# Two-block network: state-space mixer, cross-attention, product-key experts, gated recurrence

A Trainium2 kernel in Tile, and a series of changes to it. Each change is traced through the code, then its result is given.

The kernel runs a first block (convolution and state-space mixing, cross-attention, product-key experts) and then a second, modulated block over 256 tokens. Most weights stream in through `raw_load` and are split by `split` into a high and a low fp32r part, and each product with a split weight is three matmuls accumulated in PSUM tiles from the pools `mm` and `tp`. While the first block computes, calls of `ada()` build the 48 modulation columns of `adaf` for the second block, four columns per call and one call behind the matmuls. In the expert stage `route` picks the top keys and gate weights, `place` spreads the weights over the expert grid with one-hot matmuls, and the `peer_v` loop accumulates the result in the four `yb` tiles. Semaphores and slot waits follow from the recorded reads and writes of each tile.

## The inputs

The reference program's inputs, by name, type and shape:

~~~text
x: float32 [1, 256, 1024]
mem: float32 [1, 256, 1024]
positions: int32 [1, 256]
norm_mix_g: float32 [1, 1024]
w_in: float32 [1, 1024, 9060]
conv_w: float32 [1, 4, 1, 3072]
conv_b: float32 [1, 3072]
dt_bias: float32 [1, 32]
a_log: float32 [1, 32]
d_skip: float32 [1, 32]
ssd_norm_g: float32 [1, 2048]
w_attn_branch: float32 [1, 1024, 1024]
w_ssd_branch: float32 [1, 2048, 1024]
w_out: float32 [1, 1024, 1024]
norm_cross_g: float32 [1, 1024]
norm_mem_g: float32 [1, 1024]
w_cross_q: float32 [1, 1024, 1024]
w_cross_kv: float32 [1, 1024, 2048]
w_cross_out: float32 [1, 1024, 1024]
norm_ffn_g: float32 [1, 1024]
w_peer_q: float32 [1, 1024, 2048]
peer_sub_keys: float32 [1, 8, 2, 128, 128]
peer_u: float32 [1, 16384, 1024]
peer_v: float32 [1, 16384, 1024]
norm_final_g: float32 [1024]
c_2: float32 [1, 1024]
ctx_2: float32 [1, 256, 1024]
c_ctx_2: float32 [1024]
w_ada_2: float32 [1, 1024, 6144]
b_ada_2: float32 [1, 6144]
norm_mix_2: float32 [1, 1024]
norm_ffn_2: float32 [1, 1024]
w_in_2: float32 [1, 1024, 3584]
lb_logits_fwd_2: float32 [1, 512]
lb_logits_bwd_2: float32 [1, 512]
hg_norm_2: float32 [1, 512]
sgu_norm_g_2: float32 [1, 512]
sgu_norm_b_2: float32 [1, 512]
w_spatial_2: float32 [1, 4, 128, 128]
b_spatial_2: float32 [1, 4, 128]
w_out_2: float32 [1, 1024, 1024]
w_up_2: float32 [1, 1024, 5632]
conv_w_2: float32 [1, 3, 3, 2816]
conv_b_2: float32 [1, 2816]
w_down_2: float32 [1, 2816, 1024]
norm_final_2: float32 [1024]
~~~

## The kernel

This version passes the check below. Parts that the changes do not touch are left out, as marked.

~~~python
from contextlib import ExitStack
import concourse.bass as bass
import concourse.tile as tile
from concourse import mybir
from concourse._compat import with_exitstack
F32 = mybir.dt.float32
F32R = mybir.dt.float32r
BF = mybir.dt.bfloat16
HF = mybir.dt.float16
I32 = mybir.dt.int32
U32 = mybir.dt.uint32
AF = mybir.ActivationFunctionType
ALU = mybir.AluOpType
AX = mybir.AxisListType
PSUM = bass.MemoryType.PSUM
EPS = 1e-6
GSC = 16384.0
NEG = -3.0e38
TAKEN = -3.39e38
TAKEN_LIM = -3.2e38
VEC = {}
_o = 0
for _n, _w in (
    ("norm_mix_g", 8), ("conv_w", 96), ("conv_b", 24), ("ssd_norm_g", 16), ("norm_cross_g", 8),
    ("norm_mem_g", 8), ("norm_ffn_g", 8), ("c_2", 8), ("c_ctx_2", 8), ("b_ada_2", 48),
    ("norm_mix_2", 8), ("norm_ffn_2", 8), ("hg_norm_2", 4), ("conv_w_2", 198), ("conv_b_2", 22),
    ("b_spatial_2", 4),
):
    VEC[_n] = (_o, _w)
    _o += _w
NVEC = _o
VEC_A = (0, VEC["norm_ffn_2"][0])
VEC_C = (VEC["norm_mix_2"][0], NVEC)
ROW = {}
_o = 0
for _n, _w in (
    ("dt_bias", 32), ("a_log", 32), ("d_skip", 32), ("inv", 24), ("norm_final_g", 1024),
    ("norm_final_2", 1024), ("sgu_norm_g_2", 512), ("sgu_norm_b_2", 512),
):
    ROW[_n] = (_o, _w)
    _o += _w
NROW = _o
C_GT, C_LE, C_GE, C_LT, C_ONE = (i * 128 for i in range(5))
NCST = 5 * 128
LEVELS = (1, 2, 4, 8, 16, 32, 64)
@with_exitstack
def block_kernel(ctx, tc, I, out, dbg=None, stop=None):
    nc = tc.nc
    V, S, G, PE = nc.vector, nc.scalar, nc.gpsimd, nc.tensor
    KC = 8
    def dump(name, ap):
        if dbg is not None and name in dbg:
            if ap.dtype != dbg[name].dtype:
                ap = ap.bitcast(dbg[name].dtype)
            nc.sync.dma_start(dbg[name], ap)
    const = ctx.enter_context(tc.tile_pool(name="const", bufs=1))
    stream = ctx.enter_context(tc.tile_pool(name="stream", bufs=2))
    xf = ctx.enter_context(tc.tile_pool(name="xf", bufs=1))
    tmp = [None]
    t2b = [5]
    t4b = [3]
    mm = ctx.enter_context(tc.tile_pool(name="mm", bufs=4, space=PSUM))
    tp = ctx.enter_context(tc.tile_pool(name="tp", bufs=4, space=PSUM))
    dram = ctx.enter_context(tc.tile_pool(name="dram", bufs=1, space=bass.MemoryType.DRAM))
    def T4(name="t4", dt=F32, shape=(128, 1024)):
        return tmp[0].tile(list(shape), dt, name=name, tag="t4", bufs=t4b[0])
    def T2(name="t2", dt=F32, shape=(128, 512)):
        return tmp[0].tile(list(shape), dt, name=name, tag="t2", bufs=t2b[0])
    def T1(name="t1", dt=F32, shape=(128, 256)):
        return tmp[0].tile(list(shape), dt, name=name, tag="t1", bufs=3)
    def SM(shape, name, dt=F32, bufs=2):
        return tmp[0].tile(list(shape), dt, name=name, tag=name, bufs=bufs)
    def PM(name="pm"):
        return mm.tile([128, 512], F32, name=name, tag="mm")
    def PT(name="pt"):
        return tp.tile([128, 512], F32, name=name, tag="tp")
    ident = const.tile([128, 128], F32, name="ident")
    nc.sync.dma_start(ident, I["ident"])
    nhalf = const.tile([128, 8], F32, name="nhalf")
    V.memset(nhalf, -0.5)
    env = {}
    def cs(o):
        return env["cst"][:, o:o + 128]
    def vc(n):
        o, w = VEC[n]
        return env["vec"][:, o - env["v0"]:o - env["v0"] + w]
    def load_consts(pool, rng):
        env["cst"] = pool.tile([128, NCST], F32, name="cst", tag="cst", bufs=1)
        env["vec"] = pool.tile([128, rng[1] - rng[0]], F32, name="vec", tag="vec", bufs=1)
        env["v0"] = rng[0]
        nc.sync.dma_start(env["vec"], I["vec"][:, rng[0]:rng[1]])
        nc.sync.dma_start(env["cst"], I["cst"])
    def row(n):
        o, w = ROW[n]
        return I["rows"][0:1, o:o + w].to_broadcast([128, w])
    lo_turn = [0]
    lo_pat = ["v"]
    def lo_sub(o, a, b):
        pat = lo_pat[0]
        e = pat[lo_turn[0] % len(pat)]
        lo_turn[0] += 1
        (V if e == "v" else G).tensor_sub(o, a, b)
    def split(src, shape):
        wh = stream.tile(list(shape), F32R, name="wh", tag="wh", bufs=4)
        wl = stream.tile(list(shape), F32R, name="wl", tag="wl", bufs=4)
        S.copy(wh, src)
        lo_sub(wl, src, wh)
        return wh, wl
    def raw_load(src, shape):
        r = stream.tile(list(shape), F32, name="raw", tag="raw", bufs=3)
        nc.sync.dma_start(r, src)
        return r
    def wchunks(wd):
        KQ = wd.shape[0]
        n = wd.shape[3]
        for kq in range(KQ):
            r = raw_load(wd[kq], [128, 4, n])
            for j in range(4):
                wh, wl = split(r[:, j], [128, n])
                yield kq * 4 + j, wh, wl, KQ * 4
    def proj_t(wd, x, evac):
        n = wd.shape[3]
        pb = [PM(), PM()]
        for k, wh, wl, nk in wchunks(wd):
            hi, lo = x(k)
            for t in range(2):
                o = pb[t][:, 0:n]
                ts = slice(t * 128, t * 128 + 128)
                PE.matmul(o, hi[:, ts], wh, start=k == 0, stop=False)
                PE.matmul(o, hi[:, ts], wl, start=False, stop=False)
                PE.matmul(o, lo[:, ts], wh, start=False, stop=k == nk - 1)
        for t in range(2):
            evac(t, pb[t][:, 0:n])
    def mm_f(wd, x, pool):
        pb = [pool(), pool()]
        for k, wh, wl, nk in wchunks(wd):
            hi, lo = x(k)
            for b in range(4):
                o = pb[b // 2][:, (b % 2) * 256:(b % 2) * 256 + 256]
                ns = slice(b * 128, b * 128 + 128)
                PE.matmul(o, wh[:, ns], hi, start=k == 0 and b % 2 == 0, stop=False)
                PE.matmul(o, wh[:, ns], lo, start=False, stop=False)
                PE.matmul(o, wl[:, ns], hi, start=False, stop=k == nk - 1 and b % 2 == 1)
        return [q.rearrange("p (b t) -> p b t", b=2) for q in pb]
    def proj_f(wd, x, evac):
        for i, q in enumerate(mm_f(wd, x, PM)):
            evac(i, q)
    def pair(t):
        hi, lo = t
        return lambda k: (hi[:, k], lo[:, k])
# ... lines 151 to 191 left out
    def norm_fm(src, pool, tags, gain, bias=None, name=""):
        rs = rstd([[src[:, t]] for t in range(2)], 1024, name)
        xn = []
        for t in range(2):
            x = T4("xn")
            V.tensor_scalar(x, src[:, t], rs[:, t:t + 1], None, op0=ALU.mult)
            xn.append(x)
        hi = pool.tile([128, 8, 256], F32R, name=tags[0], tag=tags[0])
        lo = pool.tile([128, 8, 256], F32R, name=tags[1], tag=tags[1])
        to_fm(lambda tt, k: xn[tt][:, k * 128:k * 128 + 128], lambda k: hi[:, k], lambda k: lo[:, k],
              8, gain, bias)
        return hi, lo
    def softmax(lg, n, w, nm="sx"):
        mx = SM([128, n], nm + "m", bufs=3)
        sm = SM([128, n], nm + "s", bufs=3)
        V.tensor_reduce(mx, lg, axis=AX.X, op=ALU.max, negate=True)
        for i in range(n):
            S.activation(lg[:, i], lg[:, i], AF.Exp, bias=mx[:, i:i + 1], accum_out=sm[:, i:i + 1])
        V.reciprocal(sm, sm)
        V.tensor_tensor(lg, lg, sm[:, :, None].to_broadcast([128, n, w]), op=ALU.mult)
    h0d = dram.tile([128, 2, 512], F32, name="h0d")
    def silu2(o, x, th, xs=None):
        S.activation(th, x, AF.Tanh, scale=0.5)
        V.scalar_tensor_tensor(o, th, 1.0, x if xs is None else xs, op0=ALU.add, op1=ALU.mult)
    adaf = const.tile([128, 48, 2], F32, name="adaf")
    hd = dram.tile([128, 2, 1024], F32, name="hd")
    with ExitStack() as pa:
        tmp[0] = pa.enter_context(tc.tile_pool(name="tA", bufs=2))
        A = pa.enter_context(tc.tile_pool(name="A", bufs=1))
        def B8(name, shape=(128, 8, 256), dt=F32):
            return A.tile(list(shape), dt, name=name, tag="b8", bufs=11)
        h = A.tile([128, 2, 1024], F32, name="h")
# ... lines 224 to 227 left out
        rowA = A.tile([128, 120], F32, name="rowA")
        nc.sync.dma_start(rowA, I["rows"][0:1, 0:120].to_broadcast([128, 120]))
        posi = A.tile([128, 2], I32, name="posi")
        nc.sync.dma_start(posi, I["positions"].rearrange("o (t p) -> p (o t)", p=128),
                          allow_slow_non_contiguous=True)
        cmask = A.tile([128, 2, 256], F32, name="cmask")
# ... lines 234 to 238 left out
        posf = A.tile([128, 2], F32, name="posf")
        V.tensor_copy(posf, posi)
        ang = A.tile([128, 2, 24], F32, name="ang")
        for t in range(2):
            V.tensor_scalar(ang[:, t], inv, posf[:, t:t + 1], None, op0=ALU.mult)
        kk_ = A.tile([128, 2, 24], F32, name="kk_")
        sin = A.tile([128, 2, 24], F32, name="sin")
        cos = A.tile([128, 2, 24], F32, name="cos")
# ... lines 247 to 256 left out
        def rope(v, nh, half, o):
            c = cos[:, :, None, o:o + half].to_broadcast([128, 2, nh, half])
            s = sin[:, :, None, o:o + half].to_broadcast([128, 2, nh, half])
            x1, x2 = v[:, :, :, 0:half], v[:, :, :, half:2 * half]
            ts = [T1("rp").rearrange("p (a b c) -> p a b c", a=2, b=8)[:, :, 0:nh, 0:half] for _ in range(3)]
            V.tensor_tensor(ts[0], x1, s, op=ALU.mult)
            V.tensor_tensor(ts[1], x2, s, op=ALU.mult)
            V.tensor_tensor(x1, x1, c, op=ALU.mult)
            V.tensor_tensor(x2, x2, c, op=ALU.mult)
            V.tensor_tensor(x1, x1, ts[1], op=ALU.subtract)
            V.tensor_tensor(x2, x2, ts[0], op=ALU.add)
        small = A.tile([128, 2, 356], F32, name="small")
        proj_t(I["w_in_s"][0], xa, lambda t, p: S.copy(small[:, t], p))
        kvt = A.tile([128, 2, 512], F32, name="kvt")
# ... lines 271 to 277 left out
        iT = A.tile([64, 5, 256], F32, name="iT")
# ... lines 279 to 286 left out
        iw = A.tile([128, 2, 4], F32, name="iw")
        V.tensor_scalar(iw, small[:, :, 320:324], 0.5, None, op0=ALU.mult)
        msk = A.tile([128, 2, 256], F32, name="msk")
# ... lines 290 to 314 left out
        kT = A.tile([128, 2, 256], F32, name="kT")
# ... lines 316 to 361 left out
        cs2 = A.tile([128, 8, 32], F32, name="cs2")
        V.memset(cs2, 0.0)
        ct2 = A.tile([128, 16], F32, name="ct2")
# ... lines 365 to 367 left out
        ada_st = [0, None]
        def ada():
            g, prev = ada_st
            if g < 12:
                p = PT()
                for kq in range(2):
                    r = raw_load(I["w_ada_2"][g, kq], [128, 4, 512])
                    for j in range(4):
                        PE.matmul(p[32 * j:32 * j + 32, :], cs2[:, kq * 4 + j], r[:, j], start=kq == 0, stop=kq == 1,
                                  tile_position=(0, 32 * j))
                ar = T2("ar")
                S.copy(ar, p)
                ada_st[0], ada_st[1] = g + 1, ar
            else:
                ada_st[1] = None
            if prev is not None:
                q = PT()
                for b in range(4):
                    PE.transpose(q[:, b * 128:b * 128 + 128], prev[:, b * 128:b * 128 + 128], ident)
                ab = adaf[:, g * 4 - 4:g * 4]
                V.tensor_reduce(ab, q.rearrange("p (b j c) -> p b c j", b=4, c=32)[:, :, 0:2], axis=AX.X, op=ALU.add)
                V.tensor_tensor(ab, ab, vc("b_ada_2")[:, g * 4 - 4:g * 4, None].to_broadcast([128, 4, 2]), op=ALU.add)
# ... lines 390 to 394 left out
        bmt = A.tile([128, 512], F32, name="bmt")
# ... lines 396 to 423 left out
        for g in (4, 5, 0, 1, 2, 3):
            proj_f(I["w_in"][3 + g], xa, conv_evac(g))
            ada()
        dump("xs0", xs[0])
        dump("bc", bc)
        dt = A.tile([128, 2, 32], F32, name="dt")
        adt = A.tile([128, 2, 32], F32, name="adt")
        eg = A.tile([128, 2, 32], F32, name="eg")
        ax = A.tile([128, 2, 32], F32, name="ax")
        za = A.tile([128, 2, 32], F32, name="za")
        zb = A.tile([128, 2, 32], F32, name="zb")
        def b2(a):
            return a[:, None, :].to_broadcast([128, 2, 32])
# ... lines 437 to 450 left out
        aneg = A.tile([128, 32], F32, name="aneg")
# ... lines 452 to 454 left out
        def hb(a, n=64):
            return a[:, :, None].to_broadcast([128, 32, n])
        def xv(a):
            return a.rearrange("p (h c) -> p h c", c=64)
# ... lines 459 to 482 left out
                              start=True, stop=True)
                    S.copy(st[:, g * 512:g * 512 + 512], q)
            for g in range(4):
                u = T4("u").rearrange("p (h l) -> p h l", h=8)
                V.tensor_tensor(u, cs(C_LE)[:, None, :].to_broadcast([128, 8, 128]),
                                adt[:, c, g * 8:g * 8 + 8, None].to_broadcast([128, 8, 128]), op=ALU.mult)
                for hf in range(2):
                    q = PT()
                    uh = u[:, hf * 4:hf * 4 + 4]
                    PE.matmul(q, cs(C_GT), uh, start=True, stop=True)
                    S.activation(uh, q.rearrange("p (h l) -> p h l", h=4), AF.Exp)
                V.tensor_tensor(u, u, cbm[:, None, g * 128:g * 128 + 128].to_broadcast([128, 8, 128]), op=ALU.mult)
                y = PT()
                for j in range(8):
                    hh = g * 8 + j
                    PE.matmul(y[:, j * 64:j * 64 + 64], u[:, j], xd[:, hh * 64:hh * 64 + 64],
                              start=True, stop=True)
                xg = xs[c][:, g * 512:g * 512 + 512]
                V.tensor_tensor(xg, xg, y, op=ALU.add)
                if c == 1:
                    q = PT()
                    PE.matmul(q, bc[:, 4 + g, 128:256], st[:, g * 512:g * 512 + 512], start=True, stop=True)
                    yo = T2("yo")
                    V.tensor_tensor(xv(yo), xv(q), eg[:, 1, g * 8:g * 8 + 8, None].to_broadcast([128, 8, 64]),
                                    op=ALU.mult)
                    V.tensor_tensor(xg, xg, yo, op=ALU.add)
        dump("y1", xs[1])
        z = [B8(f"z{t}", (128, 2048)) for t in range(2)]
        for g in range(4):
            def zf(t, p, g=g):
                zs = z[t][:, g * 512:g * 512 + 512]
                silu2(zs, p, zs)
                xg = xs[t][:, g * 512:g * 512 + 512]
                V.tensor_tensor(xg, xg, zs, op=ALU.mult)
            proj_t(I["w_in"][9 + g], xa, zf)
            ada()
        mk = B8("mk")
        mv = B8("mv", (128, 2, 1024))
        with ExitStack() as pmem:
            mt = B8("mt", (128, 2, 1024))
            mr = I["mem"].rearrange("o (t p) d -> p (o t) d", p=128)
            nc.sync.dma_start(mt, mr)
            rs = rstd([[mt[:, t]] for t in range(2)], 1024, "mem")
            for t in range(2):
                V.tensor_scalar(mt[:, t], mt[:, t], rs[:, t:t + 1], None, op0=ALU.mult)
            mh, ml = B8("mh", dt=F32R), B8("ml", dt=F32R)
            to_fm(lambda tt, k: mt[:, tt, k * 128:k * 128 + 128], lambda k: mh[:, k], lambda k: ml[:, k], 8,
                  lambda k: vc("norm_mem_g")[:, k:k + 1])
            xm = pair((mh, ml))
            for g in range(2):
                proj_f(I["w_cross_kv"][g], xm,
                       lambda i, p, g=g: S.copy(mk[:, g * 4 + i * 2:g * 4 + i * 2 + 2], p))
                ada()
            for g in range(2):
                proj_t(I["w_cross_kv"][2 + g], xm,
                       lambda t, p, g=g: S.copy(mv[:, t, g * 512:g * 512 + 512], p))
                ada()
        gc = A.tile([128, 8], F32, name="gc")
        V.scalar_tensor_tensor(gc, adaf[:, 8:16, 1], 1.0, vc("norm_mix_2"), op0=ALU.add, op1=ALU.mult)
        ct = B8("ct", (128, 2, 1024))
        nc.sync.dma_start(ct, I["ctx"].rearrange("o (t p) d -> p (o t) d", p=128))
        rs = rstd([[ct[:, t]] for t in range(2)], 1024, "ctx")
        for t in range(2):
            V.tensor_scalar(ct[:, t], ct[:, t], rs[:, t:t + 1], None, op0=ALU.mult)
        ch, cl = B8("ch", dt=F32R), B8("cl", dt=F32R)
        to_fm(lambda tt, k: ct[:, tt, k * 128:k * 128 + 128], lambda k: ch[:, k], lambda k: cl[:, k], 8,
              lambda k: gc[:, k:k + 1], lambda k: adaf[:, k, 1:2])
        cv = B8("cv8", (128, 2, 512))
        zer = A.tile([128, 256], BF, name="zer")
        V.memset(zer, 0.0)
        ckt = B8("ckt", (128, 4, 512))
        for d in range(2):
            ck = T4("ck", shape=(128, 4, 256))
            cd = T4("cd", shape=(128, 4, 256))
            V.memset(cd[:, :, 0:1] if d else cd[:, :, 255:256], 1.0)
            def cf(i, p, d=d, ck=ck, cd=cd):
                th = T2("cth", shape=(128, 2, 256))
                S.activation(th, p, AF.Tanh, scale=0.5)
                hs = slice(i * 2, i * 2 + 2)
                V.tensor_scalar(ck[:, hs], th, -0.5, 0.5, op0=ALU.mult, op1=ALU.add)
                dst, src = (cd[:, hs, 1:256], th[:, :, 0:255]) if d else (cd[:, hs, 0:255], th[:, :, 1:256])
                V.tensor_scalar(dst, src, 0.5, 0.5, op0=ALU.mult, op1=ALU.add)
            proj_f(I["w_in_2"][d], pair((ch, cl)), cf)
            for hh in range(4):
                ch_ = cd[:, hh] if d else cd[:, hh, ::-1]
                V.tensor_tensor_scan(ch_, ch_, zer, 1.0, ALU.mult, ALU.add)
            V.tensor_tensor(ck, ck, cd, op=ALU.mult)
            for t in range(2):
                q = PT()
                for hh in range(4):
                    PE.transpose(q[:, hh * 128:hh * 128 + 128], ck[:, hh, t * 128:t * 128 + 128], ident)
                S.copy(ckt[:, d * 2 + t], q)
        proj_t(I["w_in_2"][2], pair((ch, cl)), lambda t, p: S.copy(cv[:, t], p))
        for d in range(2):
            p = PT()
            for hh in range(4):
                hs = slice(hh * 128, hh * 128 + 128)
                for t in range(2):
                    PE.matmul(p[:, hs], ckt[:, d * 2 + t, hs], cv[:, t, hs], start=t == 0, stop=t == 1)
            hc = T2("hc")
            S.copy(hc, p)
            nc.sync.dma_start(h0d[:, d], hc)
        dump("adaf", adaf)
        rs = rstd([[xs[t][:, 0:1024], xs[t][:, 1024:2048]] for t in range(2)], 2048, "ssd", half=True)
        for t in range(2):
# ... lines 588 to 594 left out
        for g in range(2):
            def gate(i, p, dst):
                S.activation(dst[:, i * 2:i * 2 + 2], p, AF.Tanh, scale=0.5)
            def br0(i, p, gt):
                o = gm[:, g * 4 + i * 2:g * 4 + i * 2 + 2]
                V.scalar_tensor_tensor(o, gt[:, i * 2:i * 2 + 2], 1.0, p, op0=ALU.add, op1=ALU.mult)
            def br1(i, p, gt):
                sl = slice(g * 4 + i * 2, g * 4 + i * 2 + 2)
                t = gt[:, i * 2:i * 2 + 2]
                V.scalar_tensor_tensor(t, t, 1.0, p, op0=ALU.add, op1=ALU.mult)
                V.tensor_tensor(gm[:, sl], gm[:, sl], t, op=ALU.add)
                S.mul(gh[:, sl], gm[:, sl], 0.5)
                V.scalar_tensor_tensor(gl[:, sl], gm[:, sl], 0.5, gh[:, sl].bitcast(F32), op0=ALU.mult, op1=ALU.subtract)
            g0 = T4("g0").rearrange("p (b t) -> p b t", b=4)
# ... lines 609 to 614 left out
        def add_h(g):
            def f(t, p):
                hs = h[:, t, g * 512:g * 512 + 512]
                V.tensor_tensor(hs, hs, p, op=ALU.add)
            return f
        for g in range(2):
            proj_t(I["w_out"][g], pair((gh, gl)), add_h(g))
        dump("h1", h)
        xt = norm_fm(h, xf, ("xhi", "xlo"), lambda k: vc("norm_cross_g")[:, k:k + 1])
        qx = B8("qx")
        for g in range(2):
            proj_f(I["w_cross_q"][g], pair(xt),
                   lambda i, p, g=g: S.copy(qx[:, g * 4 + i * 2:g * 4 + i * 2 + 2], p))
        oh, ol = B8("oh", dt=F32R), B8("ol", dt=F32R)
        for hh in range(4):
            pT = T4("pT").rearrange("p (m t) -> p m t", m=2)[:, :, 0:256]
            p = PT()
            pv = p.rearrange("p (t m) -> p t m", t=2)
            for t in range(2):
                for j in range(2):
                    PE.matmul(pv[:, t], qx[:, 2 * hh + j, t * 128:t * 128 + 128], mk[:, 2 * hh + j],
                              start=j == 0, stop=j == 1)
            lg = T2("lg")
            lv = lg.rearrange("p (t m) -> p t m", t=2)
            V.tensor_scalar(lv, pv, 1.0 / 16, None, op0=ALU.mult)
            softmax(lv, 2, 256)
            q = PT()
            qv = q.rearrange("p (m t) -> p m t", m=2)
            for m in range(2):
                for t in range(2):
                    PE.transpose(qv[:, m, t * 128:t * 128 + 128], lv[:, t, m * 128:m * 128 + 128], ident)
            S.copy(pT, qv)
            po = PT()
            ov = po.rearrange("p (b t) -> p b t", b=2)
            for j in range(2):
                b = 2 * hh + j
                for m in range(2):
                    PE.matmul(ov[:, j], mv[:, m, b * 128:b * 128 + 128], pT[:, m], start=m == 0, stop=m == 1)
            S.copy(oh[:, 2 * hh:2 * hh + 2], ov)
            V.tensor_sub(ol[:, 2 * hh:2 * hh + 2], ov, oh[:, 2 * hh:2 * hh + 2])
        for g in range(2):
            proj_t(I["w_cross_out"][g], pair((oh, ol)), add_h(g))
        dump("h2", h)
        xt = norm_fm(h, xf, ("xhi", "xlo"), lambda k: vc("norm_ffn_g")[:, k:k + 1])
        nc.sync.dma_start(hd, h)
    if stop == "A":
        return
    NB = 40
    N1, N2 = 2 * NB, 128 - 2 * NB
    with ExitStack() as pp:
        E = pp.enter_context(tc.tile_pool(name="E", bufs=2))
        X1P = pp.enter_context(tc.tile_pool(name="X1P", bufs=1))
        x1 = X1P.tile([128, N1, 256], F32, name="x1")
        eab = X1P.tile([128, 2, 256], HF, name="eab")
        gwb = X1P.tile([128, 2, 256], HF, name="gwb")
        iorep = X1P.tile([128, 128, 8], HF, name="iorep")
        def u_pair(bp, pool):
            r = raw_load(I["peer_u"][bp], [128, 2, 8, 128])
            p = pool()
            hi, lo = xt
            for i in range(2):
                o = p[:, i * 256:i * 256 + 256]
                for k in range(8):
                    if k % 4 == 0:
                        wh, wl = split(r[:, i, k:k + 4], [128, 4, 128])
                    PE.matmul(o, wh[:, k % 4], hi[:, k], start=k == 0 and i == 0, stop=False)
                    PE.matmul(o, wh[:, k % 4], lo[:, k], start=False, stop=False)
                    PE.matmul(o, wl[:, k % 4], hi[:, k], start=False, stop=k == 7 and i == 1)
            return p
        def pre(n):
            p = u_pair(n, PM)
            S.activation(x1[:, 2 * n:2 * n + 2], p.rearrange("p (b t) -> p b t", b=2), AF.Gelu)
        npre = 0
        with ExitStack() as pr:
            R = pr.enter_context(tc.tile_pool(name="R", bufs=2))
            iota = R.tile([128, 128], F32, name="iota", bufs=1)
            nc.sync.dma_start(iota, I["iota"])
            V.tensor_copy(iorep, iota[:, :, None].to_broadcast([128, 128, 8]))
            iob = iorep[:, 0:16, 0]
            sc_ = [R.tile([128, 2048], F32, name=f"s{t}", bufs=1) for t in range(2)]
            def qry(g):
                sk = R.tile([128, 512], F32, name="sk")
                nc.sync.dma_start(sk, I["sub_keys"][:, g * 512:g * 512 + 512])
                qf = R.tile([128, 4, 256], F32, name="qf", bufs=1)
                def f(i, p):
                    S.copy(qf[:, i * 2:i * 2 + 2], p)
                    if i == 0:
                        return
                    for t in range(2):
                        q = PT()
                        for j in range(4):
                            PE.matmul(q[:, j * 128:j * 128 + 128], qf[:, j, t * 128:t * 128 + 128],
                                      sk[:, j * 128:j * 128 + 128], start=True, stop=True)
                        S.copy(sc_[t][:, g * 512:g * 512 + 512], q)
                return f
            def top16(src, vals, idxs):
                V.max(vals[:, 0:8], src)
                V.max_index(idxs[:, 0:8], vals[:, 0:8], src)
                V.match_replace(src, vals[:, 0:8], src, TAKEN)
                V.max(vals[:, 8:16], src)
                V.max_index(idxs[:, 8:16], vals[:, 8:16], src)
            def route(t):
                val = R.tile([128, 16, 16], F32, name="val")
                idx = R.tile([128, 16, 16], U32, name="idx")
                for hp in range(16):
                    top16(sc_[t][:, hp * 128:hp * 128 + 128], val[:, hp], idx[:, hp])
                    if hp % 4 == 3:
                        yield
                idf = R.tile([128, 16, 16], HF, name="idf")
                V.tensor_copy(idf, idx)
                cand = R.tile([128, 8, 16, 16], F32, name="cand", bufs=1)
                eq = R.tile([128, 8, 16, 16], HF, name="eq", bufs=1)
                vv = val.rearrange("p (h two) k -> p h two k", two=2)
                iv = idf.rearrange("p (h two) k -> p h two k", two=2)
                B4 = [128, 8, 16, 16]
                V.tensor_tensor(cand, vv[:, :, 0, :, None].to_broadcast(B4),
                                vv[:, :, 1, None, :].to_broadcast(B4), op=ALU.add)
                yield
                top = R.tile([128, 8, 16], F32, name="top")
                ci = R.tile([128, 8, 16], U32, name="ci")
                for hh in range(8):
                    top16(cand[:, hh].rearrange("p a b -> p (a b)"), top[:, hh], ci[:, hh])
                    if hh % 2:
                        yield
                ee = R.tile([128, 3, 128], F32, name="ee")
                for w in range(2):
                    cu = R.tile([128, 8, 16], U32, name="cu", bufs=1)
                    if w == 0:
                        V.tensor_single_scalar(cu, ci, 4, op=ALU.logical_shift_right)
                    else:
                        V.tensor_single_scalar(cu, ci, 15, op=ALU.bitwise_and)
                    cf_ = R.tile([128, 8, 16], HF, name="cf", bufs=1)
                    V.tensor_copy(cf_, cu)
                    V.tensor_tensor(eq, cf_[:, :, :, None].to_broadcast(B4),
                                    iob[:, None, None].to_broadcast(B4), op=ALU.is_equal)
                    V.tensor_tensor(eq, eq, iv[:, :, w, None, :].to_broadcast(B4), op=ALU.mult)
                    V.tensor_reduce(ee[:, w].rearrange("p (h k) -> p h k", h=8), eq, axis=AX.X, op=ALU.add)
                    yield
                gw = ee[:, 2].rearrange("p (h k) -> p h k", h=8)
                V.tensor_tensor(gw, top, top[:, :, 0:1].to_broadcast([128, 8, 16]), op=ALU.subtract)
                S.activation(gw, gw, AF.Exp)
                gs = R.tile([128, 8], F32, name="gs")
                V.tensor_reduce(gs, gw, axis=AX.X, op=ALU.add)
                V.reciprocal(gs, gs)
                V.tensor_tensor(gw, gw, gs[:, :, None].to_broadcast([128, 8, 16]), op=ALU.mult)
                q = PT()
                for w in range(3):
                    PE.transpose(q[:, w * 128:w * 128 + 128], ee[:, w], ident)
                ts = slice(t * 128, t * 128 + 128)
                S.copy(eab[:, :, ts], q[:, 0:256].rearrange("p (w t) -> p w t", w=2))
                gr = R.tile([128, 128], F32, name="gr", bufs=1)
                S.mul(gr, q[:, 256:384], GSC)
                for i in range(2):
                    V.tensor_copy(gwb[:, i, ts], gr)
                    if i < 1:
                        V.tensor_tensor(gr, gr, gwb[:, i, ts], op=ALU.subtract)
                yield
            for g in range(4):
                proj_f(I["w_peer_q"][g], pair(xt), qry(g))
            lo_pat[0] = "p"
            for t in range(2):
                for n_, _ in enumerate(route(t)):
                    if n_ % 4:
                        pre(npre)
                        npre += 1
        lo_pat[0] = "v"
        X2P = pp.enter_context(tc.tile_pool(name="X2P", bufs=1))
        x2e = X2P.tile([128, N2, 256], F32, name="x2e")
        def place(t0, b0, nb, evac):
            oa = E.tile([128, 128, 8], HF, name="oa")
            oe = E.tile([128, N1, 8], HF, name="oe")[:, 0:nb]
            ob = E.tile([128, 2, N1, 8], HF, name="ob")[:, :, 0:nb]
            t8 = slice(t0, t0 + 8)
            V.tensor_tensor(oa, iorep, eab[:, 0, None, t8].to_broadcast([128, 128, 8]), op=ALU.is_equal)
            V.tensor_tensor(oe, iorep[:, b0:b0 + nb], eab[:, 1, None, t8].to_broadcast([128, nb, 8]), op=ALU.is_equal)
            for i in range(2):
                V.tensor_tensor(ob[:, i], oe, gwb[:, i, None, t8].to_broadcast([128, nb, 8]), op=ALU.mult)
            per = 512 // nb
            for j0 in range(0, 8, per):
                q = PT()
                jn = min(per, 8 - j0)
                for j in range(jn):
                    for i in range(2):
                        PE.matmul(q[:, j * nb:j * nb + nb], oa[:, :, j0 + j], ob[:, i, :, j0 + j],
                                  start=i == 0, stop=i == 1)
                evac(q[:, 0:jn * nb].rearrange("p (t b) -> p b t", b=nb), slice(t0 + j0, t0 + j0 + jn))
        ng = 0
        n0 = npre
        for n in range(n0, NB):
            pre(n)
            while ng * (NB - n0) < 32 * (n + 1 - n0):
                place(8 * ng, N1, N2, lambda q, ts: S.mul(x2e[:, :, ts], q, 1.0 / GSC))
                ng += 1
        yb = [PM(f"y{i}") for i in range(4)]
        order = list(range(NB, 64)) + list(range(NB))
        ng = 0
        M1 = 64 - NB
        pu = {0: u_pair(order[0], PT)}
        for n, bp in enumerate(order):
            if n + 1 < M1:
                pu[n + 1] = u_pair(order[n + 1], PT)
            p = pu.pop(n, None)
            r = raw_load(I["peer_v"][bp], [128, 2, 1024])
            for i in range(2):
                if bp >= NB:
                    w = E.tile([128, 256], F32, name="w")
                    S.activation(w, p[:, i * 256:i * 256 + 256], AF.Gelu)
                    V.tensor_tensor(w, w, x2e[:, 2 * bp + i - N1], op=ALU.mult)
                else:
                    w = x1[:, 2 * bp + i]
                ah_ = E.tile([128, 256], F32R, name="ah_")
                al_ = E.tile([128, 256], F32R, name="al_")
                S.copy(ah_, w)
                V.tensor_sub(al_, w, ah_)
                st_, sp_ = n == 0 and i == 0, n == 63 and i == 1
                for hf in range(2):
                    vh, vl = split(r[:, i, hf * 512:hf * 512 + 512], [128, 512])
                    for t in range(2):
                        ts = slice(t * 128, t * 128 + 128)
                        o = yb[t * 2 + hf]
                        PE.matmul(o, ah_[:, ts], vh, start=st_, stop=False)
                        PE.matmul(o, ah_[:, ts], vl, start=False, stop=False)
                        PE.matmul(o, al_[:, ts], vh, start=False, stop=sp_)
            while n < M1 and ng * M1 < 32 * (n + 1):
                place(8 * ng, 0, N1, lambda q, ts: V.scalar_tensor_tensor(
                    x1[:, :, ts], q, 1.0 / GSC, x1[:, :, ts], op0=ALU.mult, op1=ALU.mult))
                ng += 1
    tmp[0] = ctx.enter_context(tc.tile_pool(name="tC", bufs=2))
    C = ctx.enter_context(tc.tile_pool(name="C", bufs=1))
    def K1(shape, name, bufs=1, dt=F32):
        return C.tile(list(shape), dt, name=name, tag=name, bufs=bufs)
    h0 = K1([128, 2, 512], "h0")
    nc.sync.dma_start(h0, h0d)
    dump("h0", h0)
    load_consts(C, VEC_C)
    x2 = K1([128, 2, 1024], "x2")
    nc.sync.dma_start(x2, hd)
    nfg = K1([128, 1024], "nfg")
    nc.sync.dma_start(nfg, row("norm_final_g"))
    lmask = K1([128, 7, 128], "lmask", dt=I32)
    nc.sync.dma_start(lmask, I["lmask"])
    for t in range(2):
        for hf in range(2):
            xs_ = x2[:, t, hf * 512:hf * 512 + 512]
            V.tensor_tensor(xs_, xs_, yb[t * 2 + hf], op=ALU.add)
    rs = rstd([[x2[:, t]] for t in range(2)], 1024, "fin")
    for t in range(2):
        V.scalar_tensor_tensor(x2[:, t], x2[:, t], rs[:, t:t + 1], nfg, op0=ALU.mult, op1=ALU.mult)
    dump("x2", x2)
    if stop == "B":
        return
    gm1 = K1([128, 8], "gm1")
    gm2 = K1([128, 8], "gm2")
    V.scalar_tensor_tensor(gm1, adaf[:, 8:16, 0], 1.0, vc("norm_mix_2"), op0=ALU.add, op1=ALU.mult)
    V.scalar_tensor_tensor(gm2, adaf[:, 32:40, 0], 1.0, vc("norm_ffn_2"), op0=ALU.add, op1=ALU.mult)
    xt = norm_fm(x2, xf, ("xhi", "xlo"), lambda k: gm1[:, k:k + 1], lambda k: adaf[:, k, 0:1])
    xa = pair(xt)
    ws = K1([128, 4, 128], "ws")
    nc.sync.dma_start(ws, I["w_spatial"])
    sgr = K1([128, 1024], "sgr")
    nc.sync.dma_start(sgr, I["rows"][0:1, ROW["sgu_norm_g_2"][0]:ROW["sgu_norm_g_2"][0] + 1024].to_broadcast([128, 1024]))
    ut = K1([128, 2, 512], "ut")
    vg = K1([128, 2, 512], "vg")
    kF = [K1([128, 2, 4, 128], f"kF{d}") for d in range(2)]
    vt = K1([128, 2, 512], "vt")
    qF = K1([128, 2, 4, 128], "qF")
    Pf, Sf, Pb, Sb = (K1([128, 2, 4, 128], n_) for n_ in ("Pf", "Sf", "Pb", "Sb"))
    V.memset(Sf, 1.0)
    V.memset(Pb, 1.0)
    def heads(a):
        return a.rearrange("p (h t) -> p h t", h=4)
    def flat(a):
        return a.rearrange("p t h k -> p (t h k)")
    def hview(a, i):
        return a.rearrange("p t h k -> p h t k")[:, 2 * i:2 * i + 2]
    def tview(a):
        return a.rearrange("p h (t k) -> p h t k", t=2)
    for d in range(2):
        def fe(i, p, d=d):
            th = T2("th", shape=(128, 2, 256))
            S.activation(th, p, AF.Tanh, scale=0.5)
            V.tensor_scalar(hview((Pf, Sb)[d], i), tview(th), 0.5, 0.5, op0=ALU.mult, op1=ALU.add)
            V.tensor_scalar(hview(kF[d], i), tview(th), -0.5, 0.5, op0=ALU.mult, op1=ALU.add)
        proj_f(I["w_in_2"][d], xa, fe)
    def qe(i, p):
        th = T2("th", shape=(128, 2, 256))
        silu2(th, p, th)
        V.tensor_scalar(hview(qF, i), tview(th), 0.5 * 128.0 ** -0.5, None, op0=ALU.mult)
    proj_f(I["w_in_2"][3], xa, qe)
    Ss = K1([128, 2, 4, 128], "Ss")
    def scores(kl, ql, t):
        p = PT()
        for hh in range(4):
            PE.matmul(p[:, hh * 128:hh * 128 + 128], kl[:, t, hh], ql[:, t, hh], start=True, stop=True)
        return heads(p)
    SH = [128, 2, 4, 128]
# ... lines 911 to 915 left out
        def half(a, w, L=L):
            return flat(a).rearrange("p (n w l) -> p n w l", w=2, l=L)[:, :, w]
        def tot(a, w, j, L=L):
            return half(a, w)[:, :, j:j + 1].to_broadcast([128, 512 // L, L])
# ... lines 920 to 948 left out
        def b4(a):
            return a[:, :, None].to_broadcast([128, 4, 128])
# ... lines 951 to 994 left out
    def ge(t, p):
        s_ = T2("sg")
        silu2(s_, p, s_)
        V.tensor_tensor(mix[:, t, 0:512], mix[:, t, 0:512], s_, op=ALU.mult)
# ... lines 999 to 1009 left out
    mh = xf.tile([128, 8, 256], F32R, name="mixh", tag="xhi")
    ml = xf.tile([128, 8, 256], F32R, name="mixl", tag="xlo")
    to_fm(lambda tt, k: mix[:, tt, k * 128:k * 128 + 128], lambda k: mh[:, k], lambda k: ml[:, k], 8,
          lambda k: vc("hg_norm_2")[:, k:k + 1] if k < 4 else None)
    def add_x2(t, g, p, gate):
        s_ = T2("gx")
        fs = slice(g * 512, g * 512 + 512)
        V.tensor_tensor(s_, p, gate[:, fs], op=ALU.mult)
        V.tensor_tensor(x2[:, t, fs], x2[:, t, fs], s_, op=ALU.add)
# ... lines 1019 to 1026 left out
    def grid(a):
        return a.rearrange("p (r w) -> p r w", w=64)
    def up(g):
        wd = raw_load(I["w_down"][g], [128, 2, 1024])
        def f(i, p):
# ... lines 1032 to 1053 left out
            for hf in range(2):
                vh, vl = split(wd[:, i, hf * 512:hf * 512 + 512], [128, 512])
                for t in range(2):
                    ts = slice(t * 128, t * 128 + 128)
                    o = dn[t * 2 + hf]
                    PE.matmul(o, fh[:, ts], vh, start=b == 0, stop=False)
                    PE.matmul(o, fh[:, ts], vl, start=False, stop=False)
                    PE.matmul(o, fl_[:, ts], vh, start=False, stop=b == 21)
        return f
    pu = {0: mm_f(I["w_up"][0], pair(xt), PT)}
# ... lines 1064 to 1078 left out
def _blk(w, n=512):
    import numpy as np
    K, N = w.shape
    return np.ascontiguousarray(w.reshape(K // 512, 4, 128, N // n, n).transpose(3, 0, 2, 1, 4))
# ... lines 1083 to 1104 left out
    def fm(v):
        return v.reshape(-1, 128).T
# ... lines 1107 to 1129 left out
def kernel(**inputs):
# ... lines 1131 to 1135 left out
    aps = {n: nc.dram_tensor(n, a.shape, mybir.dt.from_np(a.dtype), kind="ExternalInput").ap()
           for n, a in arrays.items()}
    o = nc.dram_tensor("y", (256, 1024), F32, kind="ExternalOutput").ap()
# ... lines 1139 to 1143 left out
~~~

## The check

Each version is built for the chip and then run in the instruction-level simulator with its race detector on. The run must end, and the outputs must be finite and agree with the reference within bounds. A version can fail by a data race (a PSUM bank conflict among them), a semaphore race, a deadlock, NaN or inf, wrong values, a read of memory that it has not written, or a refusal by the build. The simulator fills memory that was never written with NaN and refuses most reads of bytes that still belong to an earlier tile. Tile gives a tile its slot at its first write; tiles of one tag take their slots in the order in which the code first writes them, while other ready work may be reordered; a deadlock over slots is found when the kernel is built.

## Change 1, to the kernel above

~~~diff
--- before.py
+++ after.py
@@ -6,7 +6,6 @@
 F32 = mybir.dt.float32
 F32R = mybir.dt.float32r
 BF = mybir.dt.bfloat16
-HF = mybir.dt.float16
 I32 = mybir.dt.int32
 U32 = mybir.dt.uint32
 AF = mybir.ActivationFunctionType
@@ -14,7 +13,6 @@
 AX = mybir.AxisListType
 PSUM = bass.MemoryType.PSUM
 EPS = 1e-6
-GSC = 16384.0
 NEG = -3.0e38
 TAKEN = -3.39e38
 TAKEN_LIM = -3.2e38
@@ -665,9 +663,9 @@
         E = pp.enter_context(tc.tile_pool(name="E", bufs=2))
         X1P = pp.enter_context(tc.tile_pool(name="X1P", bufs=1))
         x1 = X1P.tile([128, N1, 256], F32, name="x1")
-        eab = X1P.tile([128, 2, 256], HF, name="eab")
-        gwb = X1P.tile([128, 2, 256], HF, name="gwb")
-        iorep = X1P.tile([128, 128, 8], HF, name="iorep")
+        eab = X1P.tile([128, 2, 256], BF, name="eab")
+        gwb = X1P.tile([128, 3, 256], BF, name="gwb")
+        iorep = X1P.tile([128, 128, 8], BF, name="iorep")
         def u_pair(bp, pool):
             r = raw_load(I["peer_u"][bp], [128, 2, 8, 128])
             p = pool()
@@ -720,10 +718,10 @@
                     top16(sc_[t][:, hp * 128:hp * 128 + 128], val[:, hp], idx[:, hp])
                     if hp % 4 == 3:
                         yield
-                idf = R.tile([128, 16, 16], HF, name="idf")
+                idf = R.tile([128, 16, 16], BF, name="idf")
                 V.tensor_copy(idf, idx)
                 cand = R.tile([128, 8, 16, 16], F32, name="cand", bufs=1)
-                eq = R.tile([128, 8, 16, 16], HF, name="eq", bufs=1)
+                eq = R.tile([128, 8, 16, 16], BF, name="eq", bufs=1)
                 vv = val.rearrange("p (h two) k -> p h two k", two=2)
                 iv = idf.rearrange("p (h two) k -> p h two k", two=2)
                 B4 = [128, 8, 16, 16]
@@ -743,7 +741,7 @@
                         V.tensor_single_scalar(cu, ci, 4, op=ALU.logical_shift_right)
                     else:
                         V.tensor_single_scalar(cu, ci, 15, op=ALU.bitwise_and)
-                    cf_ = R.tile([128, 8, 16], HF, name="cf", bufs=1)
+                    cf_ = R.tile([128, 8, 16], BF, name="cf", bufs=1)
                     V.tensor_copy(cf_, cu)
                     V.tensor_tensor(eq, cf_[:, :, :, None].to_broadcast(B4),
                                     iob[:, None, None].to_broadcast(B4), op=ALU.is_equal)
@@ -763,10 +761,10 @@
                 ts = slice(t * 128, t * 128 + 128)
                 S.copy(eab[:, :, ts], q[:, 0:256].rearrange("p (w t) -> p w t", w=2))
                 gr = R.tile([128, 128], F32, name="gr", bufs=1)
-                S.mul(gr, q[:, 256:384], GSC)
-                for i in range(2):
+                S.copy(gr, q[:, 256:384])
+                for i in range(3):
                     V.tensor_copy(gwb[:, i, ts], gr)
-                    if i < 1:
+                    if i < 2:
                         V.tensor_tensor(gr, gr, gwb[:, i, ts], op=ALU.subtract)
                 yield
             for g in range(4):
@@ -781,13 +779,13 @@
         X2P = pp.enter_context(tc.tile_pool(name="X2P", bufs=1))
         x2e = X2P.tile([128, N2, 256], F32, name="x2e")
         def place(t0, b0, nb, evac):
-            oa = E.tile([128, 128, 8], HF, name="oa")
-            oe = E.tile([128, N1, 8], HF, name="oe")[:, 0:nb]
-            ob = E.tile([128, 2, N1, 8], HF, name="ob")[:, :, 0:nb]
+            oa = E.tile([128, 128, 8], BF, name="oa")
+            oe = E.tile([128, N1, 8], BF, name="oe", bufs=1)[:, 0:nb]
+            ob = E.tile([128, 3, N1, 8], BF, name="ob", bufs=1)[:, :, 0:nb]
             t8 = slice(t0, t0 + 8)
             V.tensor_tensor(oa, iorep, eab[:, 0, None, t8].to_broadcast([128, 128, 8]), op=ALU.is_equal)
             V.tensor_tensor(oe, iorep[:, b0:b0 + nb], eab[:, 1, None, t8].to_broadcast([128, nb, 8]), op=ALU.is_equal)
-            for i in range(2):
+            for i in range(3):
                 V.tensor_tensor(ob[:, i], oe, gwb[:, i, None, t8].to_broadcast([128, nb, 8]), op=ALU.mult)
             per = 512 // nb
             for j0 in range(0, 8, per):
@@ -803,7 +801,7 @@
         for n in range(n0, NB):
             pre(n)
             while ng * (NB - n0) < 32 * (n + 1 - n0):
-                place(8 * ng, N1, N2, lambda q, ts: S.mul(x2e[:, :, ts], q, 1.0 / GSC))
+                place(8 * ng, N1, N2, lambda q, ts: S.copy(x2e[:, :, ts], q))
                 ng += 1
         yb = [PM(f"y{i}") for i in range(4)]
         order = list(range(NB, 64)) + list(range(NB))
@@ -836,8 +834,7 @@
                         PE.matmul(o, ah_[:, ts], vl, start=False, stop=False)
                         PE.matmul(o, al_[:, ts], vh, start=False, stop=sp_)
             while n < M1 and ng * M1 < 32 * (n + 1):
-                place(8 * ng, 0, N1, lambda q, ts: V.scalar_tensor_tensor(
-                    x1[:, :, ts], q, 1.0 / GSC, x1[:, :, ts], op0=ALU.mult, op1=ALU.mult))
+                place(8 * ng, 0, N1, lambda q, ts: V.tensor_tensor(x1[:, :, ts], x1[:, :, ts], q, op=ALU.mult))
                 ng += 1
     tmp[0] = ctx.enter_context(tc.tile_pool(name="tC", bufs=2))
     C = ctx.enter_context(tc.tile_pool(name="C", bufs=1))
~~~

The change moves the routing and placement tiles from fp16 to bf16, splits the gate weight into three terms in gwb and ob instead of two, gives oe and ob one buffer each, and removes the GSC scaling. Two things are to be checked: whether the terms of ob that the matmuls of place sum carry the gate weight within bounds, and whether every index in iorep, eab, idf and cf_ is exact in bf16.

`route` fills three slices of `gwb`: each `i` copies `gr` in bf16, and for `i < 2` that copy is subtracted from the fp32 `gr`. `oe` is 0 or 1, so `ob[:, i]` holds each slice unrounded. The matmuls run `for i in range(2)` with `stop=i == 1` and add two terms. bf16 has 8 significant bits, so one term leaves at most 2^-8 of the weight and two leave at most 2^-16. The third slice of `ob` is written and no matmul reads it. bf16 has the exponent range of fp32, so small unscaled weights survive, and the factor is gone from `gr` and from both evacuations alike.

`iorep` and `idf` hold 0 to 127, `cf_` holds 0 to 15, and `eab` holds the transposed indices, again 0 to 127. bf16 represents every integer up to 256, so all of them are exact.

With one slot each, `oe` and `ob` of a call wait for the products and matmuls of the preceding call. Those need nothing from the later call, so no circle forms.

Verdict: it passes the check.

Result: the version passed the check.

## Change 2, to the kernel above

~~~diff
--- before.py
+++ after.py
@@ -803,7 +803,7 @@
         for n in range(n0, NB):
             pre(n)
             while ng * (NB - n0) < 32 * (n + 1 - n0):
-                place(8 * ng, N1, N2, lambda q, ts: S.mul(x2e[:, :, ts], q, 1.0 / GSC))
+                place(8 * ng, N1, N2, lambda q, ts: S.copy(x2e[:, :, ts], q))
                 ng += 1
         yb = [PM(f"y{i}") for i in range(4)]
         order = list(range(NB, 64)) + list(range(NB))
@@ -836,8 +836,7 @@
                         PE.matmul(o, ah_[:, ts], vl, start=False, stop=False)
                         PE.matmul(o, al_[:, ts], vh, start=False, stop=sp_)
             while n < M1 and ng * M1 < 32 * (n + 1):
-                place(8 * ng, 0, N1, lambda q, ts: V.scalar_tensor_tensor(
-                    x1[:, :, ts], q, 1.0 / GSC, x1[:, :, ts], op0=ALU.mult, op1=ALU.mult))
+                place(8 * ng, 0, N1, lambda q, ts: V.tensor_tensor(x1[:, :, ts], x1[:, :, ts], q, op=ALU.mult))
                 ng += 1
     tmp[0] = ctx.enter_context(tc.tile_pool(name="tC", bufs=2))
     C = ctx.enter_context(tc.tile_pool(name="C", bufs=1))
~~~

The change replaces the two evacuations of place that multiply by 1.0 / GSC with a plain copy into x2e and a plain multiply into x1. Two things are to be checked: whether the in-place multiply on x1 pairs each element with its own element of the view of q, and whether the values in x2e and x1 have the scale that the peer_v products need.

`evac` receives `q[:, 0:jn * nb].rearrange("p (t b) -> p b t", b=nb)`, a view of 128 by `nb` by `jn`. With `nb` = `N1` = 80 it has the shape of `x1[:, :, ts]`, and column `j*nb + b` of `q` is token `j`, key `b`. Output and first input name the same elements of `x1`, so each element meets its own factor. The pairing holds.

`route` executes `S.mul(gr, q[:, 256:384], GSC)` with `GSC = 16384.0`, and `gwb` splits that scaled value. `oa` and `oe` are 0 or 1, so `q` in `place` is 16384 times the gate weight. The copy puts this factor into `x2e`, and the multiply puts it into `x1`. In the `peer_v` loop `w` is either GELU times `x2e` or `x1` itself, and it goes straight into `ah_` and `al_`. The four `yb` tiles therefore hold 16384 times the expert output.

`x2` is loaded unscaled from `hd` and `yb` is added to it. The factor `rs` applied afterwards scales both parts equally, so the expert part swamps the residual and the output is wrong.

Verdict: it gives wrong values.

Result: the version gave wrong values.

~~~text
output 0 (1, 256, 1024): relative error 7.584e-01 (under 2e-2 is asked for); farthest at (0, 55, 850): 3.2514307498931885 for -4.970493793487549
~~~

## Change 3, on top of change 1

~~~diff
--- before.py
+++ after.py
@@ -792,9 +792,9 @@
                 q = PT()
                 jn = min(per, 8 - j0)
                 for j in range(jn):
-                    for i in range(2):
+                    for i in range(3):
                         PE.matmul(q[:, j * nb:j * nb + nb], oa[:, :, j0 + j], ob[:, i, :, j0 + j],
-                                  start=i == 0, stop=i == 1)
+                                  start=i == 0, stop=i == 2)
                 evac(q[:, 0:jn * nb].rearrange("p (t b) -> p b t", b=nb), slice(t0 + j0, t0 + j0 + jn))
         ng = 0
         n0 = npre
~~~

The change makes the matmul loop of place run over three terms of ob instead of two and moves the stop flag to the third. Two things are to be checked: whether all three slices of ob are written from written slices of gwb before the matmuls read them, and whether the start and stop flags make each column group of q the sum of exactly its own terms.

`route` writes `gwb[:, i, ts]` for `i` in `range(3)`, and its two calls cover columns 0:128 and 128:256. Both generators run to their end before the first call of `place`. Inside `place` the loop `for i in range(3)` multiplies each slice of `gwb` by `oe` into `ob[:, i]`, for all `nb` keys and 8 tokens. The matmuls read `ob[:, i, :, j0 + j]` with `i` from 0 to 2, so every byte they read was written in the same call, and the recorded dependency makes them wait for it.

For one `j` the three matmuls address the same columns `j * nb:j * nb + nb`. The first has start, the third has stop. The Trainium skill (PSUM — Partial Sum Buffer) says that a start clears the written bits of the whole bank and leaves the data. These matmuls into one bank of one tile keep the order of the code, so the groups follow one another, and group `j` has all its terms when group `j + 1` clears the bits. Six groups of 80 columns or eight of 48 fit the 512 of a bank. Each group is the sum of its three terms.

Verdict: it passes the check.

Result: the version passed the check.

## Change 4, to the kernel above

~~~diff
--- before.py
+++ after.py
@@ -665,9 +665,9 @@
         E = pp.enter_context(tc.tile_pool(name="E", bufs=2))
         X1P = pp.enter_context(tc.tile_pool(name="X1P", bufs=1))
         x1 = X1P.tile([128, N1, 256], F32, name="x1")
-        eab = X1P.tile([128, 2, 256], HF, name="eab")
-        gwb = X1P.tile([128, 2, 256], HF, name="gwb")
-        iorep = X1P.tile([128, 128, 8], HF, name="iorep")
+        eab = X1P.tile([128, 2, 256], BF, name="eab")
+        gwb = X1P.tile([128, 3, 256], BF, name="gwb")
+        iorep = X1P.tile([128, 128, 8], BF, name="iorep")
         def u_pair(bp, pool):
             r = raw_load(I["peer_u"][bp], [128, 2, 8, 128])
             p = pool()
~~~

The change turns eab, gwb and iorep from fp16 into bf16 and gives gwb a third slice, leaving the other routing and placement tiles in fp16. Two things are to be checked: whether every slice of gwb that place reads has been written by route, and whether the gate weight, split into bf16 terms and multiplied into the fp16 ob, stays within bounds.

In `route` the loop `for i in range(2)` writes `gwb[:, 0, ts]` and `gwb[:, 1, ts]`, for both values of `t`, so columns 0 to 255 are covered. In `place` the loop that builds `ob` also runs `for i in range(2)`. It reads slices 0 and 1 only; slice 2 has neither writer nor reader. Every slice that is read has been written.

`gr` is the softmax weight times 16384, so it is at most 16384, below the fp16 limit of 65504. The first bf16 term leaves at most 2^-8 of it, and the second leaves at most 2^-16. A bf16 term has 8 significant bits and fp16 has 11, so the product with `oe`, which is 0 or 1, enters `ob` exactly. Only terms below 2^-17 can round, to the fp16 subnormal step of 2^-24, and after `1.0 / GSC` that step is 2^-38.

The indices in `iorep` and `eab` run from 0 to 127 and are exact in bf16, so `oa` and `oe` mark the right keys, and `iob`, 0 to 15, still equals the fp16 `cf_` where it should. `oa` and `ob` are both fp16 for the matmul.

Verdict: it passes the check.

Result: the version passed the check.

## Change 5, to the kernel above

~~~diff
--- before.py
+++ after.py
@@ -720,10 +720,10 @@
                     top16(sc_[t][:, hp * 128:hp * 128 + 128], val[:, hp], idx[:, hp])
                     if hp % 4 == 3:
                         yield
-                idf = R.tile([128, 16, 16], HF, name="idf")
+                idf = R.tile([128, 16, 16], BF, name="idf")
                 V.tensor_copy(idf, idx)
                 cand = R.tile([128, 8, 16, 16], F32, name="cand", bufs=1)
-                eq = R.tile([128, 8, 16, 16], HF, name="eq", bufs=1)
+                eq = R.tile([128, 8, 16, 16], BF, name="eq", bufs=1)
                 vv = val.rearrange("p (h two) k -> p h two k", two=2)
                 iv = idf.rearrange("p (h two) k -> p h two k", two=2)
                 B4 = [128, 8, 16, 16]
@@ -743,7 +743,7 @@
                         V.tensor_single_scalar(cu, ci, 4, op=ALU.logical_shift_right)
                     else:
                         V.tensor_single_scalar(cu, ci, 15, op=ALU.bitwise_and)
-                    cf_ = R.tile([128, 8, 16], HF, name="cf", bufs=1)
+                    cf_ = R.tile([128, 8, 16], BF, name="cf", bufs=1)
                     V.tensor_copy(cf_, cu)
                     V.tensor_tensor(eq, cf_[:, :, :, None].to_broadcast(B4),
                                     iob[:, None, None].to_broadcast(B4), op=ALU.is_equal)
~~~

The change turns idf, eq and cf_ in route from fp16 into bf16, while iob, the other operand of the comparison, stays fp16. Two things are to be checked: whether the comparison of cf_ with iob matches exactly one position per candidate across the two dtypes, and whether every index held in idf and eq is exact in bf16 when the reduction writes it to ee.

`ci` is a position among the 256 candidates of a head. `cu` is its upper four bits for `w == 0` and its lower four bits otherwise, so `cf_` holds integers from 0 to 15, exact in bf16. `iob` is `iorep[:, 0:16, 0]`, the values 0 to 15 in fp16, exact as well. The Trainium skill (VectorE: DVE Perf Modes) gives the engine's arithmetic as fp32 internally, so both operands are compared as the same fp32 integers. Sixteen distinct values against one of them give exactly one match, and `eq` receives one 1 and fifteen 0s.

`idf` is copied from `idx`, which `V.max_index` fills with positions inside a slice 128 wide. These are 0 to 127, and bf16 represents every integer up to 256. The product `eq` times `iv` is then 0 or one such index, stored exactly. `V.tensor_reduce` along the last axis adds sixteen values of which at most one is nonzero, and writes the fp32 tile `ee`. No rounding occurs, so `eab` receives the correct keys.

Verdict: it passes the check.

Result: the version passed the check.

## Change 6, to the kernel above

~~~diff
--- before.py
+++ after.py
@@ -781,9 +781,9 @@
         X2P = pp.enter_context(tc.tile_pool(name="X2P", bufs=1))
         x2e = X2P.tile([128, N2, 256], F32, name="x2e")
         def place(t0, b0, nb, evac):
-            oa = E.tile([128, 128, 8], HF, name="oa")
-            oe = E.tile([128, N1, 8], HF, name="oe")[:, 0:nb]
-            ob = E.tile([128, 2, N1, 8], HF, name="ob")[:, :, 0:nb]
+            oa = E.tile([128, 128, 8], BF, name="oa")
+            oe = E.tile([128, N1, 8], BF, name="oe", bufs=1)[:, 0:nb]
+            ob = E.tile([128, 3, N1, 8], BF, name="ob", bufs=1)[:, :, 0:nb]
             t8 = slice(t0, t0 + 8)
             V.tensor_tensor(oa, iorep, eab[:, 0, None, t8].to_broadcast([128, 128, 8]), op=ALU.is_equal)
             V.tensor_tensor(oe, iorep[:, b0:b0 + nb], eab[:, 1, None, t8].to_broadcast([128, nb, 8]), op=ALU.is_equal)
~~~

The change turns oa, oe and ob in place from fp16 into bf16, gives ob a third slice, and gives oe and ob one buffer each. Two things are to be checked: whether the terms of the fp16 gwb keep enough precision in ob for the sums in q to be within bounds, and whether each call of place can reuse the single slots of oe and ob only after their readers are done.

`gwb` holds two fp16 terms of the weight times 16384, each with 11 significant bits. The product with `oe`, 0 or 1, is now stored in bf16 with 8 bits. The first term changes by at most 2^-8 of itself. The second is at most 2^-11 of the weight, so its own rounding is below 2^-18. The gate weights are positive, so a sum in `q` is off by about 0.4 percent at most. This scales expert outputs after the keys were chosen, and `x2` adds them to an unrounded residual. The precision is lower, and the values stay within bounds. Both loops run `for i in range(2)`, so the third slice of `ob` is neither written nor read.

The first write of `oe` in a call waits for the two products of the preceding call that read the slot. The first write of `ob` waits for that call's 16 matmuls. Those need their own `oa`, `ob` and a `PT()` slot, which the evacuations of preceding calls, the Gelu reads of earlier `u_pair` tiles or, for the first calls, the reads of the `q` tiles of `qry` and `route` free. Nothing there waits on the later call, so the single slots pass on in order.

Verdict: it passes the check.

Result: the version passed the check.
